# A change to a kernel

A Trainium2 kernel in Tile. Each change is traced through the code before it is run; then its result is given, and at the end why.

## The inputs

From the reference program:

~~~python
D_MODEL = 1024
BATCH = 1
SEQ = 256
DEPTH = 4
HEAD_DIM = 64
N_HEADS = D_MODEL // HEAD_DIM
SWA_KV_HEADS = max(1, N_HEADS // 8)
N_MIXERS = 3
SB_BLOCK = 128
MOBA_BLOCK = 256
MOBA_TOPK = 3
MOBA_QCHUNK = 16
SWA_WINDOW = 128
ROPE_THETA = 10000.0
D_FF = -(-8 * D_MODEL // (3 * 256)) * 256
EPS = 1e-6
kernel_name = "hybrid_sb_moba_swa_adaln_trunk"
_drawn_inputs = setup_inputs
def setup_inputs(seed: int = 0) -> dict:
    key = jax.random.key(seed)
    ks = jax.random.split(key, 20)
    d = D_MODEL
    hd = N_HEADS * HEAD_DIM
    n_sb, n_moba, n_swa = (DEPTH + 2) // 3, (DEPTH + 1) // 3, DEPTH // 3
    def nrm(k, shape, scale):
        return jax.random.normal(k, shape, jnp.float32) * scale
    return {
        "x": nrm(ks[0], (BATCH, SEQ, d), 1.0),
        "c": nrm(ks[1], (BATCH, d), 1.0),
        "ada_w": nrm(ks[2], (DEPTH, d, 6 * d), 0.5 * d ** -0.5),
        "ada_b": nrm(ks[3], (DEPTH, 6 * d), 0.02),
        "norm_gain": 1.0 + nrm(ks[4], (DEPTH, 2, d), 0.02),
        "ffn_w_gate": nrm(ks[5], (DEPTH, d, D_FF), d ** -0.5),
        "ffn_w_up": nrm(ks[6], (DEPTH, d, D_FF), d ** -0.5),
        "ffn_w_down": nrm(ks[7], (DEPTH, D_FF, d), D_FF ** -0.5),
        "sb_w_in": nrm(ks[8], (n_sb, d, 3 * hd), d ** -0.5),
        "sb_w_out": nrm(ks[9], (n_sb, hd, d), hd ** -0.5),
        "moba_w_in": nrm(ks[10], (n_moba, d, 3 * hd), d ** -0.5),
        "moba_qk_gain": 1.0 + nrm(ks[11], (n_moba, 2, HEAD_DIM), 0.02),
        "moba_w_out": nrm(ks[12], (n_moba, hd, d), hd ** -0.5),
        "swa_w_in": nrm(ks[13], (n_swa, d, (N_HEADS + 2 * SWA_KV_HEADS) * HEAD_DIM), d ** -0.5),
        "swa_qk_gain": 1.0 + nrm(ks[14], (n_swa, 2, HEAD_DIM), 0.02),
        "swa_sinks": nrm(ks[15], (n_swa, N_HEADS), 0.5),
        "swa_w_out": nrm(ks[16], (n_swa, hd, d), hd ** -0.5),
    }
def setup_inputs(seed=0):
    import zlib
    import numpy as np
    out = dict(_drawn_inputs(seed))
    spreads = {}
    factors = {'norm_gain': 4.028, 'moba_qk_gain': 8.0, 'swa_qk_gain': 8.0, 'swa_sinks': 200.0}
    for name, (base, spread) in spreads.items():
        noise = np.random.default_rng([zlib.crc32(name.encode()), seed]).standard_normal(out[name].shape)
        drawn = base * np.exp(spread * noise) if base else spread * noise
        out[name] = __import__('jax').numpy.asarray(drawn.astype(out[name].dtype))
    for name, factor in factors.items():
        out[name] = (out[name] * factor).astype(out[name].dtype)
    return out
~~~

## The kernel

This version passes the check below.

~~~python
from contextlib import ExitStack
import numpy as np
import concourse.bass as bass
import concourse.tile as tile
from concourse import mybir
from concourse._compat import with_exitstack
F32 = mybir.dt.float32
F32R = mybir.dt.float32r
BF16 = mybir.dt.bfloat16
AF = mybir.ActivationFunctionType
ALU = mybir.AluOpType
AX = mybir.AxisListType
PSUM = bass.MemoryType.PSUM
P = 128
D = 1024
S = 256
KT = D // P
DEPTH = 4
NH = 16
HD = 64
DFF = 2816
FT = DFF // P
EPS = 1e-6
CH = 2048
NEG = -1.0e30
QK_SCALE = HD ** -0.5
LOG_EXP = "natural_log_exp_and_others"
SILU = "silu_and_others"
MIX = [i % 3 for i in range(DEPTH)]
MOD_ORDER = (
    [(c, k) for k in range(KT) for c in (1, 0)]
    + [(2, k) for k in range(KT)]
    + [(c, k) for k in range(KT) for c in (4, 3)]
    + [(5, k) for k in range(KT)]
)
OUT_HELD = 4
ADA_LAG = 200
W_LAG = 30
MIXER_ADA = {3: 20}
LATE = [3, 1000, 1000, 1000]
FFN_ADA = [20, 20, 14, 0]
SX = S + 2
def n_chunks(kind):
    return {0: 4 + 8 + 4, 1: 4 + 8 + 4, 2: 4 + 1 + 4}[kind] + FT + FT // 2
@with_exitstack
def trunk(ctx: ExitStack, tc, wst, ada, xin, cin, small0, small1, masks, qkg, sinks, ropec, out, depth=DEPTH):
    nc = tc.nc
    sb = lambda name, bufs: ctx.enter_context(tc.tile_pool(name=name, bufs=bufs))
    cpool = sb("const", 1)
    rawp = sb("raw", 5)
    hip = sb("whi", 3)
    lop = sb("wlo", 3)
    xpool = sb("x", 1)
    hpool = sb("h", 1)
    apool = sb("act", 22)
    opool = sb("tmp", 2)
    small = sb("small", 2)
    pp = ctx.enter_context(tc.tile_pool(name="ps", bufs=1, space=PSUM))
    PBUFS = {"pj": 1, "wo": 2, "z": 2, "at": 2, "o": 1}
    def ptile(tag):
        return pp.tile([P, 512], F32, tag=tag, name=f"ps_{tag}", bufs=PBUFS[tag])
    def atile(dt, name):
        return apool.tile([P, 512], dt, tag="act", name=name)
    total_w = sum(n_chunks(MIX[l]) for l in range(depth))
    layer_w = [n_chunks(MIX[l]) for l in range(depth)]
    N_ADA = len(MOD_ORDER) // 2
    events = []
    queue = [("a", l, i) for l in range(depth) for i in range(N_ADA)]
    w = 0
    for l in range(depth):
        n_att = layer_w[l] - FT - FT // 2
        done = 0
        if l == 0:
            for i in range(KT):
                events += [queue.pop(0), ("w", w)]
                w += 1
            done = w
        for slots, last in ((n_att - done, (l, MIXER_ADA.get(l, 20))), (FT + FT // 2, (l + 1, FFN_ADA[l]))):
            n_ada = sum(e[1:] < last for e in queue)
            for i in range(slots):
                events.append(("w", w))
                w += 1
                at = lambda i: min(n_ada, max(i * n_ada // slots, min(4, i))) if slots > FT else n_ada * i * (i + LATE[l]) // (slots * (slots + LATE[l]))
                for _ in range(at(i + 1) - at(i)):
                    events.append(queue.pop(0))
    assert not queue
    w_event = {e[1]: n for n, e in enumerate(events) if e[0] == "w"}
    a_event = {(e[1], e[2]): n for n, e in enumerate(events) if e[0] == "a"}
    raws = {}
    split = {}
    mods = {}
    state = {"dma": 0, "prep": 0, "after": {}}
    cact = cpool.tile([P, D], F32, name="cact")
    def follow(a, b):
        tc.add_manual_dep(
            b.ins, a.ins.name,
            mybir.DependencyInfo(mybir.DependencyClass.NoSync, mybir.DependencyReason.DATA),
            reason="table set order",
        )
    def filler(engine, ins):
        if engine in state["after"]:
            follow(state["after"][engine], ins)
    def issue(n):
        while state["dma"] <= min(n, len(events) - 1):
            e = events[state["dma"]]
            t = rawp.tile([P, CH], F32, tag="raw", name="raw")
            src = wst[e[1]] if e[0] == "w" else ada[e[1] * N_ADA + e[2]]
            nc.sync.dma_start(t, src)
            raws[state["dma"]] = t
            state["dma"] += 1
    def mod_at(l, c, k):
        i = MOD_ORDER.index((c, k))
        if not (l == 0 and i < 2 * KT):
            i = MOD_ORDER.index((c, KT - 1))
        prep(a_event[(l, i // 2)])
        return mod_col(l, c, k)
    def mod_col(l, c, k):
        return mods[l][:, c * KT + k : c * KT + k + 1]
    def ada_chunk(l, i, raw):
        if l not in mods:
            mods[l] = small.tile([P, 48], F32, tag="mod", name="mod")
        m = mods[l]
        for j in range(2):
            c, k = MOD_ORDER[2 * i + j]
            filler("v", nc.vector.scalar_tensor_tensor(
                raw[:, j * D : (j + 1) * D], raw[:, j * D : (j + 1) * D], 1.0, cact,
                ALU.mult, ALU.mult, accum_out=mod_col(l, c, k),
            ))
        cks = [MOD_ORDER[2 * i], MOD_ORDER[2 * i + 1]]
        if l == 0 and i < KT:
            k = cks[0][1]
            both = lambda a: a.rearrange("p (c k) -> p c k", c=2)[:, :, k]
            nc.vector.tensor_add(both(m[:, : 2 * KT]), both(m[:, : 2 * KT]), both(adab_sb[:, : 2 * KT]))
            sc = mod_col(l, 1, k)
            nc.vector.scalar_tensor_tensor(sc, sc, 1.0, gain_sb[:, k : k + 1], ALU.add, ALU.mult)
            todo = []
        elif cks[1][1] == KT - 1:
            todo = [(c, 0, KT) for c in sorted({c for c, _ in cks})]
        else:
            todo = []
        for c, k, n in todo:
            sl = slice(c * KT + k, c * KT + k + n)
            bsl = slice(l * 48 + sl.start, l * 48 + sl.stop)
            nc.vector.tensor_add(m[:, sl], m[:, sl], adab_sb[:, bsl])
            if c in (1, 4):
                g0 = (l * 2 + (c == 4)) * KT + k
                nc.vector.scalar_tensor_tensor(
                    m[:, sl], m[:, sl], 1.0, gain_sb[:, g0 : g0 + n], ALU.add, ALU.mult
                )
    def prep(n):
        n = min(n, len(events) - 1)
        while state["prep"] <= n:
            i = state["prep"]
            issue(i)
            e, raw = events[i], raws.pop(i)
            if e[0] == "a":
                with tc.high_priority(-ADA_LAG):
                    ada_chunk(e[1], e[2], raw)
            else:
                hi = hip.tile([P, CH], F32R, tag="hi", name="hi")
                lo = lop.tile([P, CH], F32R, tag="lo", name="lo")
                with tc.high_priority(-W_LAG):
                    H = CH // 2
                    for j in range(2):
                        cols = slice(j * H, (j + 1) * H)
                        filler("s", nc.scalar.copy(hi[:, cols], raw[:, cols]))
                        filler("v", nc.vector.tensor_sub(lo[:, cols], raw[:, cols], hi[:, cols].bitcast(F32)))
                split[e[1]] = (hi, lo)
            state["prep"] += 1
            issue(i + 4)
    def need(wi, ahead=2):
        prep(w_event[min(wi + ahead, total_w - 1)])
        return split[wi]
    crow = cpool.tile([1, D], F32, name="crow")
    nc.sync.dma_start(crow, cin)
    early = cpool.tile([P, DEPTH * 64], F32, name="early")
    nc.sync.dma_start(early, small0)
    adab_sb = early[:, 0 : DEPTH * 48]
    gain_sb = early[:, DEPTH * 48 :]
    xall = xpool.tile([P, KT * S], F32, name="x")
    for i in range(0, KT * S, 512):
        nc.sync.dma_start(xall[:, i : i + 512], xin[:, i : i + 512])
    xT = [xall[:, k * S : (k + 1) * S] for k in range(KT)]
    issue(3)
    ident = cpool.tile([P, P], F32, name="ident")
    identb = cpool.tile([P, P], BF16, name="identb")
    mask_b = cpool.tile([P, 3 * P], BF16, name="maskb")
    causal_b, window_b, strict_b = mask_b[:, 0:P], mask_b[:, 0 : 2 * P], mask_b[:, 2 * P :]
    sink_sb = cpool.tile([P, NH], F32, name="sinks")
    mean_w = cpool.tile([P, P], F32, name="meanw")
    nc.vector.memset(mean_w, 1.0 / D)
    ones = cpool.tile([1, P], F32, name="ones")
    nc.vector.memset(ones, 1.0)
    eps_t = cpool.tile([P, 1], F32, name="eps")
    nc.vector.memset(eps_t, EPS)
    part = None
    for i in range(0, KT * S, 512):
        sq = opool.tile([P, 512], F32, tag="e", name="sq0", bufs=3)
        state["after"]["s"] = nc.scalar.activation(sq, xall[:, i : i + 512], AF.Square)
        if part is not None:
            state["after"]["v"] = nc.vector.tensor_add(sq, sq, part)
        part = sq
    state["after"]["v"] = nc.vector.tensor_add(part[:, :S], part[:, :S], part[:, S:])
    acc = {"p": ptile("at")}
    nc.tensor.matmul(acc["p"][:, :S], mean_w, part[:, :S], start=True, stop=True)
    tables = {"users": [], "load": None}
    for n in range(2):
        ps = ptile("z")
        cols = slice(n * 512, (n + 1) * 512)
        nc.tensor.matmul(ps, ones, crow[:, cols], start=True, stop=True)
        tables["users"].append(nc.scalar.activation(cact[:, cols], ps, AF.Silu))
    def table_set(name):
        tables["load"] = nc.scalar.preload_act_table_set(name)
        for u in tables["users"]:
            follow(u, tables["load"])
        tables["users"] = []
    def uses_table(ins):
        if tables["load"] is not None:
            follow(tables["load"], ins)
        tables["users"].append(ins)
        return ins
    def sumsq(k, on_pe=False):
        sq = opool.tile([P, S], F32, tag="sq", name="sq", bufs=3)
        if k == KT - 1:
            nc.vector.tensor_mul(sq, xT[k], xT[k])
        else:
            nc.scalar.activation(sq, xT[k], AF.Square)
        if on_pe:
            if k == 0:
                acc["p"] = ptile("at")
            acc["m"] = nc.tensor.matmul(acc["p"][:, :S], mean_w, sq, start=k == 0, stop=k == KT - 1)
            return
        if k == 0:
            acc["t"] = sq
        elif k < KT - 1:
            a = opool.tile([P, S], F32, tag="sqa", name="sqa")
            nc.vector.tensor_add(a, acc["t"], sq)
            acc["t"] = a
        if k == KT - 2:
            acc["p"] = ptile("at")
            nc.tensor.matmul(acc["p"][:, :S], mean_w, acc["t"], start=True, stop=False)
        if k == KT - 1:
            acc["m"] = nc.tensor.matmul(acc["p"][:, :S], mean_w, sq, start=False, stop=True)
    hx = {}
    def scaled(l, sub, k):
        c_scale, c_shift = (1, 0) if sub == 0 else (4, 3)
        a, b = mod_at(l, c_scale, k), mod_at(l, c_shift, k)
        hi = hpool.tile([P, SX], F32R, tag=f"hh{k}", name="hxh")
        lo = hpool.tile([P, SX], F32R, tag=f"hl{k}", name="hxl")
        nc.scalar.activation(hi[:, :S], xT[k], AF.Identity, scale=a)
        nc.vector.scalar_tensor_tensor(lo[:, :S], xT[k], a, hi[:, :S].bitcast(F32), ALU.mult, ALU.subtract)
        b2 = b.to_broadcast([P, 2])
        nc.vector.tensor_copy(hi[:, S:], b2)
        nc.vector.tensor_sub(lo[:, S:], b2, hi[:, S:].bitcast(F32))
        hx[k] = (hi, lo)
    def norm(l, sub, wi=None, tags=None):
        c_scale, c_shift = (1, 0) if sub == 0 else (4, 3)
        rstd = opool.tile([P, S], F32, tag="rstd", name="rstd", bufs=1)
        if sub == 0:
            table_set(LOG_EXP)
        uses_table(nc.scalar.activation(rstd, acc["p"][:, :S], AF.Ln, bias=eps_t))
        uses_table(nc.scalar.activation(rstd, rstd, AF.Exp, scale=-0.5))
        if wi is not None:
            whi, wlo = need(wi)
            banks = [ptile(t) for t in tags]
            for k in range(KT):
                for j in range(2):
                    cols = slice(k * S + j * P, k * S + (j + 1) * P)
                    mm3(banks[j][:, :SX], whi[:, cols], wlo[:, cols], *hx[k], k == 0, k == KT - 1)
        hh, hl = [], []
        for k in range(KT):
            t = opool.tile([P, S], F32, tag="ht", name="ht")
            nc.vector.scalar_tensor_tensor(t, xT[k], mod_at(l, c_scale, k), rstd, ALU.mult, ALU.mult)
            hi = hpool.tile([P, SX], F32R, tag=f"hh{k}", name="hh")[:, :S]
            lo = hpool.tile([P, SX], F32R, tag=f"hl{k}", name="hl")[:, :S]
            if k == 0:
                ins_hi = nc.vector.tensor_scalar_add(hi, t, mod_at(l, c_shift, k))
            else:
                ins_hi = nc.scalar.activation(hi, t, AF.Identity, bias=mod_at(l, c_shift, k))
            ins_lo = nc.vector.scalar_tensor_tensor(
                lo, t, mod_at(l, c_shift, k), hi.bitcast(F32), ALU.add, ALU.subtract
            )
            hh.append(hi)
            hl.append(lo)
            last = {"s": ins_hi, "v": ins_lo}
        if sub == 1:
            tables["users"].append(last["s"])
            table_set(SILU)
        state["after"] = {} if (l, sub) == (0, 0) else last
        if wi is None:
            return hh, hl
        shift = small.tile([P, 2], F32, tag="wsh", name="wsh")
        y = opool.tile([P, 512], F32, tag="e", name="wx", bufs=3)
        for j in range(2):
            nc.vector.tensor_mul(y[:, j * S : (j + 1) * S], banks[j][:, :S], rstd)
            nc.vector.tensor_copy(shift[:, j : j + 1], banks[j][:, S : S + 1])
        return hh, hl, [(y[:, j * S : (j + 1) * S], shift[:, j : j + 1]) for j in range(2)]
    def mm3(ps, whi, wlo, ahi, alo, start, stop):
        first = nc.tensor.matmul(ps, whi, ahi, start=start, stop=False, skip_group_check=True)
        nc.tensor.matmul(ps, whi, alo, start=False, stop=False, skip_group_check=True)
        nc.tensor.matmul(ps, wlo, ahi, start=False, stop=stop, skip_group_check=True)
        return first
    def tt3(ps, hhi, hlo, whi, wlo, start, stop):
        nc.tensor.matmul(ps, hhi, whi, start=start, stop=False, skip_group_check=True)
        nc.tensor.matmul(ps, hhi, wlo, start=False, stop=False, skip_group_check=True)
        nc.tensor.matmul(ps, hlo, whi, start=False, stop=stop, skip_group_check=True)
    def residual(l, c_gate, dt, ps):
        nc.vector.scalar_tensor_tensor(xT[dt], ps, mod_at(l, c_gate, dt), xT[dt], ALU.mult, ALU.add)
        sumsq(dt, c_gate == 2)
        scaled(*((l, 1) if c_gate == 2 else (l + 1, 0)), dt)
    def wide_proj(wbase, hh, hl, tags):
        ps = [[ptile(tags[0]), ptile(tags[1])], [ptile(tags[2]), ptile(tags[3])]]
        for c in range(4):
            whi, wlo = need(wbase + c)
            for kk in range(2):
                k = 2 * c + kk
                for j in range(2):
                    tok = slice(j * P, (j + 1) * P)
                    for n in range(2):
                        cols = slice(kk * D + n * 512, kk * D + (n + 1) * 512)
                        tt3(ps[j][n], hh[k][:, tok], hl[k][:, tok], whi[:, cols], wlo[:, cols], k == 0, k == KT - 1)
        return ps
    def half_proj(wbase, hh, hl, tags):
        ps = [ptile(tags[0]), ptile(tags[1])]
        for j in range(2):
            for c in range(2):
                whi, wlo = need(wbase + c, 2 - c)
                tok = slice(j * P, (j + 1) * P)
                for kk in range(4):
                    k = 4 * c + kk
                    cols = slice(kk * 512, (kk + 1) * 512)
                    tt3(ps[j], hh[k][:, tok], hl[k][:, tok], whi[:, cols], wlo[:, cols], k == 0, k == KT - 1)
        return ps
    def quarter_proj(wi, hh, hl, tags):
        ps = [ptile(tags[0]), ptile(tags[1])]
        whi, wlo = need(wi)
        for j in range(2):
            tok = slice(j * P, (j + 1) * P)
            for k in range(KT):
                cols = slice(k * S, (k + 1) * S)
                tt3(ps[j][:, :S], hh[k][:, tok], hl[k][:, tok], whi[:, cols], wlo[:, cols], k == 0, k == KT - 1)
        return ps
    def evac_v(ps):
        v = [[None, None], [None, None]]
        for j in range(2):
            for n in range(2):
                v[j][n] = atile(F32, "v")
                nc.scalar.copy(v[j][n], ps[j][n])
        return v
    def v_of(v, j, h):
        return v[j][h // 8][:, (h % 8) * HD : (h % 8 + 1) * HD]
    oT = {}
    def apply_v(pair, a_tiles, vf):
        po = ptile("o")
        ats = []
        for hh_ in range(2):
            a = a_tiles[hh_]
            pt = ptile("at")
            for b in range(3):
                blk = slice(b * P, (b + 1) * P)
                nc.tensor.transpose(pt[:, blk], a[:, blk], ident)
            at = opool.tile([P, 384], F32, tag="aT", name="aT", bufs=3)
            nc.scalar.copy(at, pt[:, :384])
            ats.append(at)
        for hh_ in range(2):
            h = 2 * pair + hh_
            rows = slice(hh_ * HD, (hh_ + 1) * HD)
            at = ats[hh_]
            nc.tensor.matmul(po[rows, 0:S], vf(1, h), at[:, P : 3 * P], start=True, stop=False, skip_group_check=True)
            last = nc.tensor.matmul(po[rows, 0:P], vf(0, h), at[:, 0:P], start=False, stop=True, skip_group_check=True)
        if pair % 2 == 0:
            oT["hi", pair // 2] = atile(F32R, "oth")
            oT["lo", pair // 2] = atile(F32R, "otl")
        cols = slice((pair % 2) * S, (pair % 2 + 1) * S)
        hi, lo = oT["hi", pair // 2][:, cols], oT["lo", pair // 2][:, cols]
        nc.scalar.copy(hi, po[:, :S])
        nc.vector.tensor_sub(lo, po[:, :S], hi.bitcast(F32))
        return last
    def o_of(part, k):
        return oT[part, k // 2][:, (k % 2) * S : (k % 2 + 1) * S]
    def out_proj(l, wbase, last_step):
        def part(reg, c, j, ks, first=None):
            whi, wlo = need(wbase + c, 3 - c if c < 2 else 2)
            for k in ks:
                cols = slice(k * S + j * P, k * S + (j + 1) * P)
                ins = mm3(reg, whi[:, cols], wlo[:, cols], o_of("hi", k), o_of("lo", k), k == 0 and first is not False, k == KT - 1)
                if first is not None and first is not False:
                    follow(first, ins)
        banks = [ptile("wo"), ptile("wo")]
        regs = [banks[dt // 2][:, (dt % 2) * S : (dt % 2 + 1) * S] for dt in range(4)]
        for k in range(KT - 1):
            for dt in range(2 if k >= OUT_HELD else 4):
                part(regs[dt], dt // 2, dt % 2, (k,), False if dt % 2 else None)
        last = last_step()
        for k in range(OUT_HELD, KT - 1):
            for dt in (2, 3):
                part(regs[dt], 1, dt % 2, (k,), last)
        for dt in range(4):
            part(regs[dt], dt // 2, dt % 2, (KT - 1,))
        for dt in range(4):
            residual(l, 2, dt, regs[dt])
        for dt, tag in zip(range(4, KT), ("pj", "z", "z", "o")):
            reg = ptile(tag)[:, :S]
            part(reg, dt // 2, dt % 2, range(KT), last)
            residual(l, 2, dt, reg)
    def scores(ps, q, k, rows, mask, diag):
        nc.tensor.matmul(ps[:, 0:S], q[rows, 0:P], k[rows, 0:S], start=True, stop=False, skip_group_check=True)
        nc.tensor.matmul(ps[:, S : S + P], q[rows, P:S], k[rows, P:S], start=False, stop=False, skip_group_check=True)
        nc.tensor.matmul(ps[:, 0 : mask.shape[1]], identb, mask, start=False, stop=True, skip_group_check=True)
        nc.tensor.matmul(ps[:, S : S + P], identb, diag, start=False, stop=True, skip_group_check=True)
    def sb_layer(l, wbase):
        qk = {}
        at = {}
        first = l == 0
        if first:
            hh, hl = norm(l, 0)
            late_constants()
        else:
            hh, hl, wx = norm(l, 0, wbase, ("z", "z"))
        def evac_qk(p, ps):
            t = opool.tile([P, 512], F32, tag="qkT", name="qkT", bufs=4)
            nc.scalar.activation(t[:, 0:S], ps[:, 0:S], AF.Copy, scale=QK_SCALE)
            nc.scalar.copy(t[:, S : 2 * S], ps[:, S : 2 * S])
            qk[p] = t
        def front_0():
            pq = [ptile(t) for t in ("pj", "z", "z", "at")]
            pv = [[ptile("wo"), ptile("wo")], [ptile("o"), ptile("at")]]
            for k in range(KT):
                whi, wlo = need(wbase + k)
                for j in range(2):
                    tok = slice(j * P, (j + 1) * P)
                    for n in range(2):
                        cols = slice(n * 512, (n + 1) * 512)
                        tt3(pv[j][n], hh[k][:, tok], hl[k][:, tok], whi[:, cols], wlo[:, cols], k == 0, k == KT - 1)
                for p in range(4):
                    for j in range(2):
                        cols = slice(D + p * S + j * P, D + p * S + (j + 1) * P)
                        mm3(pq[p][:, j * S : (j + 1) * S], whi[:, cols], wlo[:, cols], hh[k], hl[k], k == 0 and j == 0, k == KT - 1)
            for p in range(4):
                evac_qk(p, pq[p])
            return pv
        def front_n():
            (q, qb), (k, kb) = wx
            nc.vector.tensor_scalar_mul(qb, qb, QK_SCALE)
            qk[0] = opool.tile([P, 512], F32, tag="qkT", name="qkT", bufs=4)
            nc.scalar.activation(qk[0][:, 0:S], q, AF.Identity, scale=QK_SCALE, bias=qb)
            nc.scalar.activation(qk[0][:, S : 2 * S], k, AF.Identity, bias=kb)
            return wide_proj(wbase + 1, hh, hl, ("at", "wo", "wo", "o"))
        v = evac_v(front_0() if first else front_n())
        ahead = 4 if first else 1
        open_proj = {}
        def proj(p, j):
            whi, wlo = need(wbase + 4 + p)
            if j == 0:
                open_proj[p] = ptile("pj")
            ps = open_proj[p]
            for k in range(KT):
                cols = slice(k * S + j * P, k * S + (j + 1) * P)
                mm3(ps[:, j * S : (j + 1) * S], whi[:, cols], wlo[:, cols], hh[k], hl[k], k == 0, k == KT - 1)
            if j == 1:
                evac_qk(p, open_proj.pop(p))
        def weights(p):
            t = qk.pop(p)
            tiles = []
            for hd in range(2):
                z = ptile("z")
                scores(z, t[:, 0:S], t[:, S : 2 * S], slice(hd * HD, (hd + 1) * HD), strict_b, strict_b)
                zz = z[:, 0:384]
                e = opool.tile([P, 512], F32, tag="e", name="e", bufs=3)[:, 0:384]
                nc.scalar.activation(e, zz, AF.Abs)
                nc.scalar.activation(e, e, AF.Exp, scale=-1.0)
                nc.scalar.activation(e, e, AF.Ln, bias=1.0)
                a = opool.tile([P, 384], F32, tag="a", name="a", bufs=4)
                nc.scalar.activation(a, zz, AF.Relu)
                for cols in (slice(0, S), slice(S, S + P)):
                    nc.vector.tensor_tensor_scan(a[:, cols], a[:, cols], e[:, cols], 0.0, ALU.add, ALU.add)
                nc.vector.tensor_sub(a, zz, a)
                nc.scalar.activation(a, a, AF.Exp)
                tiles.append(a)
            at[p] = tiles
        def finish(p):
            return apply_v(p, at.pop(p), lambda j, h: v_of(v, j, h))
        halves = [(p, j) for p in range(ahead, 8) for j in range(2)]
        for p in range(8):
            weights(p)
            for _ in range(2 if p == 0 or not first else 1):
                if halves:
                    proj(*halves.pop(0))
            if p:
                finish(p - 1)
        out_proj(l, wbase + 12, lambda: finish(7))
    def rope_tables(which):
        gt = opool.tile([P, 2, HD], F32, tag="qkg", name="qkg", bufs=1)
        nc.sync.dma_start(gt, qkg[which].unsqueeze(0).to_broadcast([P, 2, HD]))
        rc = atile(F32, "ropec")[:, 0 : 4 * HD].rearrange("p (j c d) -> p j c d", j=2, c=2)
        nc.sync.dma_start(rc, ropec)
        tab = atile(F32, "ropet").rearrange("p (j q c d) -> p j q c d", j=2, q=2, c=2)
        hf = HD // 2
        for qk in range(2):
            g = gt[:, qk, :]
            for j in range(2):
                nc.vector.tensor_mul(tab[:, j, qk, 0, :], rc[:, j, 0, :], g)
                nc.vector.tensor_mul(tab[:, j, qk, 1, 0:hf], rc[:, j, 1, 0:hf], g[:, hf:HD])
                nc.vector.tensor_mul(tab[:, j, qk, 1, hf:HD], rc[:, j, 1, hf:HD], g[:, 0:hf])
        return tab
    def rope(src, n, tab, j, qk, rstd):
        hf = HD // 2
        s3 = src.rearrange("p (h d) -> p h d", d=HD)
        sq = opool.tile([P, 512], F32, tag="e", name="rsq", bufs=3)
        sq3 = sq[:, : n * HD].rearrange("p (h d) -> p h d", d=HD)
        nc.scalar.activation(sq[:, : n * HD], src, AF.Square)
        ss = small.tile([P, 8], F32, tag="ss", name="ss")
        nc.vector.tensor_reduce(ss[:, :n], sq3, AX.X, ALU.add)
        y = atile(F32, "roped")
        y3 = y[:, : n * HD].rearrange("p (h d) -> p h d", d=HD)
        cos = tab[:, j, qk, 0, :].unsqueeze(1).to_broadcast([P, n, HD])
        nc.vector.tensor_mul(y3, s3, cos)
        for f in range(2):
            a, b = slice(f * hf, (f + 1) * hf), slice((1 - f) * hf, (2 - f) * hf)
            sn = tab[:, j, qk, 1, a].unsqueeze(1).to_broadcast([P, n, hf])
            nc.vector.tensor_mul(sq3[:, :, a], s3[:, :, b], sn)
        nc.vector.tensor_add(y3, y3, sq3)
        t = small.tile([P, 8], F32, tag="rst", name="rst")
        nc.vector.tensor_scalar(ss[:, :n], ss[:, :n], 1.0 / HD, EPS, ALU.mult, ALU.add)
        nc.scalar.activation(t[:, :n], ss[:, :n], AF.Ln)
        nc.scalar.activation(t[:, :n], t[:, :n], AF.Exp, scale=-0.5)
        u = small.tile([P, 8], F32, tag="rsu", name="rsu")
        nc.vector.tensor_mul(u[:, :n], ss[:, :n], t[:, :n])
        nc.vector.scalar_tensor_tensor(u[:, :n], u[:, :n], -0.5, t[:, :n], ALU.mult, ALU.mult)
        nc.vector.scalar_tensor_tensor(rstd, u[:, :n], 1.5, t[:, :n], ALU.add, ALU.mult)
        return y
    def softmax(p, q, kk, rows_k, qscale, mask, sink):
        tiles = []
        for hd in range(2):
            h = 2 * p + hd
            rows = slice(hd * HD, (hd + 1) * HD)
            z = ptile("z")
            scores(z, q, kk, rows, mask, causal_b)
            mx = small.tile([P, 2], F32, tag="mx", name="mx")
            nc.vector.tensor_reduce(mx[:, 0:1], z[:, 0:S], AX.X, ALU.max)
            nc.vector.tensor_reduce(mx[:, 1:2], z[:, S : S + P], AX.X, ALU.max)
            sc = qscale[:, :, h]
            nb = small.tile([P, 2], F32, tag="nb", name="nb")
            es = None
            if sink is None:
                nc.vector.scalar_tensor_tensor(nb, mx, -1.0, sc, ALU.mult, ALU.mult)
            else:
                nc.vector.tensor_mul(mx, mx, sc)
                nc.vector.tensor_scalar(nb, mx, sink[:, h : h + 1], -1.0, ALU.max, ALU.mult)
                es = small.tile([P, 2], F32, tag="es", name="es")
                nc.scalar.activation(es, nb, AF.Exp, bias=sink[:, h : h + 1])
            a = opool.tile([P, 384], F32, tag="a", name="a", bufs=4)
            sm = small.tile([P, 2], F32, tag="sm", name="sm")
            nc.scalar.activation(a[:, 0:S], z[:, 0:S], AF.Exp, scale=sc[:, 0:1], bias=nb[:, 0:1], accum_out=sm[:, 0:1])
            nc.scalar.activation(a[:, S : S + P], z[:, S : S + P], AF.Exp, scale=sc[:, 1:2], bias=nb[:, 1:2], accum_out=sm[:, 1:2])
            if es is not None:
                nc.vector.tensor_add(sm, sm, es)
            nc.vector.reciprocal(sm, sm)
            nc.vector.tensor_scalar_mul(a[:, 0:S], a[:, 0:S], sm[:, 0:1])
            nc.scalar.activation(a[:, S : S + P], a[:, S : S + P], AF.Identity, scale=sm[:, 1:2])
            tiles.append(a)
        return tiles
    def transposed(srcs):
        pt = ptile("pj")
        for i, s in enumerate(srcs):
            nc.tensor.transpose(pt[:, i * P : (i + 1) * P], s, ident)
        return pt
    def back(wx):
        for y, b in wx:
            nc.scalar.activation(y, y, AF.Identity, bias=b)
        return transposed([y[:, j * P : (j + 1) * P] for j in range(2) for y, _ in wx])
    def moba_layer(l, wbase):
        hh, hl, wx = norm(l, 0, wbase, ("z", "z"))
        wbase += 1
        tab = rope_tables(0)
        qs = small.tile([P, 2, NH], F32, tag="qscale", name="qscale")
        q, k = {}, {}
        def rope_q(n, j, ps):
            r = small.tile([P, 8], F32, tag="rq", name="rq")
            q[j, n] = rope(ps, 8, tab, j, 0, r)
            nc.vector.tensor_scalar_mul(qs[:, j, 8 * n : 8 * n + 8], r, QK_SCALE)
        def rope_k(n, j, ps):
            r = small.tile([P, 8], F32, tag="rk", name="rk")
            y = rope(ps, 8, tab, j, 1, r)
            y3 = y.rearrange("p (h d) -> p h d", d=HD)
            nc.vector.tensor_mul(y3, y3, r.unsqueeze(2).to_broadcast([P, 8, HD]))
            k[j, n] = y
        at = {}
        qkT = {}
        def turn(p):
            n, cols = p // 4, slice((p % 4) * P, (p % 4 + 1) * P)
            pt = transposed([q[0, n][:, cols], q[1, n][:, cols], k[0, n][:, cols], k[1, n][:, cols]])
            qkT[p] = opool.tile([P, 512], F32, tag="qkT", name="qkT", bufs=4)
            nc.scalar.copy(qkT[p], pt)
        def weights(p):
            qk = qkT.pop(p)
            at[p] = softmax(p, qk[:, 0:S], qk[:, S : 2 * S], None, qs, causal_b, None)
        def finish(p):
            return apply_v(p, at.pop(p), v_head)
        def v_head(j, h):
            t, h = (va, h + 4 * j) if h < 4 else (vb[j], h - 4) if h < 12 else (vc, h - 12 + 4 * j)
            return t[:, h * HD : (h + 1) * HD]
        ps = wide_proj(wbase, hh, hl, ("pj", "wo", "wo", "o"))
        for j in range(2):
            rope_k(0, j, ps[j][1])
            rope_q(0, j, ps[j][0])
        va = atile(F32, "v")
        nc.scalar.copy(va, back(wx))
        ps = wide_proj(wbase + 4, hh, hl, ("z", "at", "z", "at"))
        for j in range(2):
            rope_k(1, j, ps[j][1])
            rope_q(1, j, ps[j][0])
        vb = []
        for ps in half_proj(wbase + 8, hh, hl, ("wo", "o")):
            vb.append(atile(F32, "v"))
            nc.scalar.copy(vb[-1], ps)
        vc = atile(F32, "v")
        for j, ps in enumerate(quarter_proj(wbase + 10, hh, hl, ("wo", "pj"))):
            nc.scalar.copy(vc[:, j * S : (j + 1) * S], ps[:, :S])
        for p in range(3):
            turn(p)
        for p in range(8):
            weights(p)
            if p:
                finish(p - 1)
            if p + 3 < 8:
                turn(p + 3)
        out_proj(l, wbase + 11, lambda: finish(7))
    def swa_layer(l, wbase):
        hh, hl, wx = norm(l, 0, wbase, ("z", "z"))
        tab = rope_tables(1)
        qs = small.tile([P, 2, NH], F32, tag="qscale", name="qscale")
        q = {}
        pb = back(wx)
        pkv = [pb[:, j * S : (j + 1) * S] for j in range(2)]
        vt = atile(F32, "vkv")
        kd = []
        for j in range(2):
            nc.scalar.copy(vt[:, j * P : (j + 1) * P], pkv[j][:, P:S])
            r = small.tile([P, 8], F32, tag="rk", name="rk")
            y = rope(pkv[j][:, 0:P], 2, tab, j, 1, r[:, 0:2])
            y3 = y[:, 0:P].rearrange("p (h d) -> p h d", d=HD)
            d = atile(F32, "kdup")
            d4 = d[:, 0:S].rearrange("p (h c d) -> p h c d", h=2, d=HD)
            for c in range(2):
                nc.vector.tensor_mul(d4[:, :, c, :], y3, r[:, 0:2].unsqueeze(2).to_broadcast([P, 2, HD]))
            kd.append(d)
        pt = transposed([kd[0][:, 0:P], kd[1][:, 0:P], kd[0][:, P:S], kd[1][:, P:S]])
        kT = atile(F32, "kTdup")
        nc.scalar.copy(kT, pt)
        def proj_q(n, tags):
            ps = half_proj(wbase + 1 + 2 * n, hh, hl, tags)
            for j in range(2):
                r = small.tile([P, 8], F32, tag="rq", name="rq")
                q[j, n] = rope(ps[j], 8, tab, j, 0, r)
                nc.vector.tensor_scalar_mul(qs[:, j, 8 * n : 8 * n + 8], r, QK_SCALE)
        at = {}
        qT = {}
        def turn(i):
            n = i // 2
            pt = transposed([q[j, n][:, (2 * (i % 2) + c) * P : (2 * (i % 2) + c + 1) * P] for c in range(2) for j in range(2)])
            t = opool.tile([P, 512], F32, tag="qkT", name="qkT", bufs=4)
            nc.scalar.copy(t, pt)
            qT[2 * i], qT[2 * i + 1] = t[:, 0:S], t[:, S : 2 * S]
        def weights(p):
            kk = kT[:, (p // 4) * S : (p // 4 + 1) * S]
            at[p] = softmax(p, qT.pop(p), kk, None, qs, window_b, sink_sb)
        def finish(p):
            return apply_v(p, at.pop(p), lambda j, h: vt[:, j * P + (h // 8) * HD : j * P + (h // 8 + 1) * HD])
        proj_q(0, ("wo", "wo"))
        turn(0)
        turn(1)
        weights(0)
        proj_q(1, ("at", "o"))
        turn(2)
        turn(3)
        for p in range(1, 8):
            weights(p)
            finish(p - 1)
        out_proj(l, wbase + 5, lambda: finish(7))
    def ffn(l, wbase):
        hh, hl, wx = norm(l, 1, wbase, ("wo", "wo"))
        ahi = [atile(F32R, "ahi") for _ in range(FT // 2)]
        alo = [atile(F32R, "alo") for _ in range(FT // 2)]
        tags = ["pj", "z", "z", "at"]
        def split_a(f, s):
            cols = slice((f % 2) * S, (f % 2 + 1) * S)
            hi, lo = ahi[f // 2][:, cols], alo[f // 2][:, cols]
            nc.scalar.copy(hi, s)
            nc.vector.tensor_sub(lo, s, hi.bitcast(F32))
        def evac(f, ps):
            s = opool.tile([P, S], F32, tag="e", name="silu", bufs=3)
            uses_table(nc.scalar.activation(s, ps[:, 0:S], AF.Silu))
            nc.vector.tensor_mul(s, s, ps[:, S : 2 * S])
            split_a(f, s)
        (g, gb), (u, ub) = wx
        uses_table(nc.scalar.activation(g, g, AF.Silu, bias=gb))
        nc.vector.scalar_tensor_tensor(g, u, ub, g, ALU.add, ALU.mult)
        split_a(0, g)
        banks = [ptile(tags[1]), ptile(tags[2])]
        ws = [need(wbase + 1, 1), need(wbase + 2, 0)]
        for k in range(KT):
            for c in range(2):
                for j in range(2):
                    cols = slice(k * S + j * P, k * S + (j + 1) * P)
                    mm3(banks[c][:, j * S : (j + 1) * S], ws[c][0][:, cols], ws[c][1][:, cols], hh[k], hl[k], k == 0 and j == 0, k == KT - 1)
        for c in range(2):
            evac(c + 1, banks[c])
        for f in range(3, FT):
            whi, wlo = need(wbase + f)
            ps = ptile(tags[f % 4])
            for j in range(2):
                for k in range(KT):
                    cols = slice(k * S + j * P, k * S + (j + 1) * P)
                    mm3(ps[:, j * S : (j + 1) * S], whi[:, cols], wlo[:, cols], hh[k], hl[k], k == 0, k == KT - 1)
            evac(f, ps)
        for dt in range(KT):
            ps = ptile("wo")
            for k in range(FT):
                i = dt * FT + k
                whi, wlo = need(wbase + FT + i // 16)
                cols = slice((i % 16) * P, (i % 16 + 1) * P)
                half = slice((k % 2) * S, (k % 2 + 1) * S)
                mm3(ps[:, :S], whi[:, cols], wlo[:, cols], ahi[k // 2][:, half], alo[k // 2][:, half], k == 0, k == FT - 1)
            if l + 1 < depth:
                residual(l, 5, dt, ps[:, :S])
            else:
                nc.vector.scalar_tensor_tensor(xT[dt], ps[:, :S], mod_at(l, 5, dt), xT[dt], ALU.mult, ALU.add)
                nc.sync.dma_start(out[dt], xT[dt])
    def late_constants():
        nc.sync.dma_start(ident, small1)
        mraw = opool.tile([P, 512], F32, tag="qkT", name="mraw", bufs=4)
        nc.sync.dma_start(mraw[:, : 3 * P], masks)
        nc.vector.tensor_copy(identb, ident)
        nc.vector.tensor_copy(mask_b, mraw[:, : 3 * P])
        nc.sync.dma_start(sink_sb, sinks.to_broadcast([P, NH]))
    prep(3)
    wbase = 0
    for l in range(depth):
        (sb_layer, moba_layer, swa_layer)[MIX[l]](l, wbase)
        wbase += layer_w[l] - FT - FT // 2
        ffn(l, wbase)
        wbase += FT + FT // 2
def _k_major(w, ks):
    n = w.shape[1]
    t = w.reshape(-1, ks, P, n).transpose(0, 2, 1, 3)
    return t.reshape(t.shape[0], P, ks * n)
def _weights(inp, depth=DEPTH):
    out = []
    for l in range(depth):
        kind, j = l % 3, l // 3
        pair = lambda w, p: w[:, np.r_[p * P : (p + 1) * P, D + p * P : D + (p + 1) * P]]
        if kind == 0:
            w = inp["sb_w_in"][j]
            if l == 0:
                out += list(_k_major(np.concatenate([w[:, 2 * D :]] + [pair(w, p) for p in range(4)], 1), 1))
            else:
                out += list(_k_major(pair(w, 0), KT)) + list(_k_major(w[:, 2 * D :], 2))
            for p in range(4 if l == 0 else 1, 8):
                out += list(_k_major(pair(w, p), KT))
            wo = inp["sb_w_out"][j]
        elif kind == 1:
            w = inp["moba_w_in"][j]
            out += list(_k_major(w[:, 2 * D : 2 * D + S], KT))
            for n in range(2):
                out += list(_k_major(w[:, np.r_[n * 512 : n * 512 + 512, D + n * 512 : D + n * 512 + 512]], 2))
            out += list(_k_major(w[:, 2 * D + S : 3 * D - S], 4))
            out += list(_k_major(w[:, 3 * D - S :], KT))
            wo = inp["moba_w_out"][j]
        else:
            w = inp["swa_w_in"][j]
            out += list(_k_major(w[:, D:], KT))
            out += list(_k_major(w[:, :512], 4))
            out += list(_k_major(w[:, 512:D], 4))
            wo = inp["swa_w_out"][j]
        for c in range(4):
            out += list(_k_major(wo[:, c * S : (c + 1) * S], KT))
        for f in range(FT):
            gu = np.concatenate([inp[n][l][:, f * P : (f + 1) * P] for n in ("ffn_w_gate", "ffn_w_up")], 1)
            out += list(_k_major(gu, KT))
        dn = inp["ffn_w_down"][l].reshape(FT, P, KT, P).transpose(2, 0, 1, 3).reshape(FT // 2, 16, P, P)
        out += list(dn.transpose(0, 2, 1, 3).reshape(FT // 2, P, CH))
    return np.ascontiguousarray(np.stack(out))
def _arrays(inp, depth=DEPTH):
    arr = {}
    arr["wst"] = _weights(inp, depth)
    aw = []
    for l in range(depth):
        tiles = inp["ada_w"][l].T.reshape(6, KT, P, D)
        for i in range(0, len(MOD_ORDER), 2):
            aw.append(np.concatenate([tiles[MOD_ORDER[i]], tiles[MOD_ORDER[i + 1]]], 1))
    arr["ada"] = np.ascontiguousarray(np.stack(aw))
    arr["xin"] = np.ascontiguousarray(inp["x"][0, ::-1].T.reshape(KT, P, S).transpose(1, 0, 2).reshape(P, KT * S))
    arr["cin"] = np.ascontiguousarray(inp["c"].reshape(1, D))
    adab = inp["ada_b"].reshape(DEPTH * 48, P).T
    gain = inp["norm_gain"].reshape(DEPTH * 2 * KT, P).T
    arr["small0"] = np.ascontiguousarray(np.concatenate([adab, gain], 1))
    arr["qkg"] = np.ascontiguousarray(np.concatenate([inp["moba_qk_gain"], inp["swa_qk_gain"]], 0))
    arr["sinks"] = np.ascontiguousarray(inp["swa_sinks"].reshape(1, NH))
    f32 = np.float32
    inv = f32(1.0) / (f32(10000.0) ** (np.arange(0, HD, 2, dtype=f32) / f32(HD)))
    ang = (np.arange(S, dtype=f32)[::-1, None] * inv[None, :]).astype(f32)
    cos, sin = np.cos(ang).astype(f32), np.sin(ang).astype(f32)
    tab = np.stack([np.concatenate([cos, cos], 1), np.concatenate([-sin, sin], 1)], 1)
    arr["ropec"] = np.ascontiguousarray(tab.reshape(2, P, 2, HD).transpose(1, 0, 2, 3))
    r, c = np.arange(P)[:, None], np.arange(P)[None, :]
    eye = (r == c).astype(f32)
    causal = np.where(c >= r, 0.0, NEG).astype(f32)
    window = np.where(c < r, 0.0, NEG).astype(f32)
    strict = np.where(c > r, 0.0, NEG).astype(f32)
    arr["small1"] = eye
    arr["masks"] = np.concatenate([causal, window, strict], 1)
    return arr
_NAMES = ["wst", "ada", "xin", "cin", "small0", "small1", "masks", "qkg", "sinks", "ropec"]
def kernel(**inputs):
    import concourse.bacc as bacc
    from concourse.bass_utils import run_bass_kernel_spmd
    arrays = _arrays({k: np.asarray(v) for k, v in inputs.items()})
    nc = bacc.Bacc("TRN2", target_bir_lowering=False, num_devices=1)
    args = [
        nc.dram_tensor(n, arrays[n].shape, mybir.dt.from_np(arrays[n].dtype), kind="ExternalInput").ap() for n in _NAMES
    ]
    args.append(nc.dram_tensor("out", (KT, P, S), F32, kind="ExternalOutput").ap())
    with tile.TileContext(nc) as tc:
        trunk(tc, *args)
    r = run_bass_kernel_spmd(nc, [arrays], core_ids=[0])
    got = r.results[0]["out"]
    return np.ascontiguousarray(got.reshape(D, S).T[::-1])[None]
~~~

## The check

Each version is built for the chip and then run in the instruction-level simulator with its race detector on. The run must end, and the outputs must be finite and agree with the reference within bounds. A version can fail by a data race, a semaphore race, a deadlock, NaN or inf, wrong values, a read of memory that it has not written, or a refusal by the build. The simulator fills memory that was never written with NaN and refuses most reads of bytes that still belong to an earlier tile. Tile gives a tile its slot at its first write; tiles of one tag take their slots in the order in which the code first writes them, while other ready work may be reordered; a deadlock over slots is found when the kernel is built.

## Change 1, to the kernel above

~~~diff
--- before.py
+++ after.py
@@ -37,6 +37,9 @@
 ADA_LAG = 200
 W_LAG = 30
 MIXER_ADA = {3: 20}
+ADA_FROM = 2
+ADA_TO = [33, 33, 33, 20]
+FILL = [2, 2, 2, 1, 0, 0, 0, 0]
 LATE = [3, 1000, 1000, 1000]
 FFN_ADA = [20, 20, 14, 0]
 SX = S + 2
@@ -80,7 +83,7 @@
             for i in range(slots):
                 events.append(("w", w))
                 w += 1
-                at = lambda i: min(n_ada, max(i * n_ada // slots, min(4, i))) if slots > FT else n_ada * i * (i + LATE[l]) // (slots * (slots + LATE[l]))
+                at = lambda i: min(n_ada, n_ada * max(0, i - ADA_FROM) // (ADA_TO[l] - ADA_FROM)) if slots > FT else n_ada * i * (i + LATE[l]) // (slots * (slots + LATE[l]))
                 for _ in range(at(i + 1) - at(i)):
                     events.append(queue.pop(0))
     assert not queue
@@ -320,9 +323,9 @@
                         cols = slice(kk * D + n * 512, kk * D + (n + 1) * 512)
                         tt3(ps[j][n], hh[k][:, tok], hl[k][:, tok], whi[:, cols], wlo[:, cols], k == 0, k == KT - 1)
         return ps
-    def half_proj(wbase, hh, hl, tags):
-        ps = [ptile(tags[0]), ptile(tags[1])]
-        for j in range(2):
+    def half_proj(wbase, hh, hl, tags, js=(0, 1)):
+        ps = {j: ptile(tags[j]) for j in js}
+        for j in js:
             for c in range(2):
                 whi, wlo = need(wbase + c, 2 - c)
                 tok = slice(j * P, (j + 1) * P)
@@ -330,7 +333,7 @@
                     k = 4 * c + kk
                     cols = slice(kk * 512, (kk + 1) * 512)
                     tt3(ps[j], hh[k][:, tok], hl[k][:, tok], whi[:, cols], wlo[:, cols], k == 0, k == KT - 1)
-        return ps
+        return [ps[j] for j in js]
     def quarter_proj(wi, hh, hl, tags):
         ps = [ptile(tags[0]), ptile(tags[1])]
         whi, wlo = need(wi)
@@ -598,33 +601,37 @@
         def finish(p):
             return apply_v(p, at.pop(p), v_head)
         def v_head(j, h):
-            t, h = (va, h + 4 * j) if h < 4 else (vb[j], h - 4) if h < 12 else (vc, h - 12 + 4 * j)
+            t, h = (va, h + 4 * j) if h < 4 else (vb[j], h - 4) if h < 12 else (vc[0], h - 12 + 4 * j)
             return t[:, h * HD : (h + 1) * HD]
-        ps = wide_proj(wbase, hh, hl, ("pj", "wo", "wo", "o"))
-        for j in range(2):
-            rope_k(0, j, ps[j][1])
-            rope_q(0, j, ps[j][0])
+        def half(rope_to, n, wi, tags, js=(0, 1)):
+            for j in js:
+                rope_to(n, j, half_proj(wi, hh, hl, tags, (j,))[0])
+        half(rope_k, 0, wbase, ("wo", "wo"))
+        half(rope_q, 0, wbase + 2, ("pj", "o"))
         va = atile(F32, "v")
         nc.scalar.copy(va, back(wx))
-        ps = wide_proj(wbase + 4, hh, hl, ("z", "at", "z", "at"))
-        for j in range(2):
-            rope_k(1, j, ps[j][1])
-            rope_q(1, j, ps[j][0])
-        vb = []
-        for ps in half_proj(wbase + 8, hh, hl, ("wo", "o")):
+        vb, vc = [], []
+        wo = ("wo", "wo")
+        def v_mid(j):
             vb.append(atile(F32, "v"))
-            nc.scalar.copy(vb[-1], ps)
-        vc = atile(F32, "v")
-        for j, ps in enumerate(quarter_proj(wbase + 10, hh, hl, ("wo", "pj"))):
-            nc.scalar.copy(vc[:, j * S : (j + 1) * S], ps[:, :S])
-        for p in range(3):
-            turn(p)
+            nc.scalar.copy(vb[j], half_proj(wbase + 4, hh, hl, wo, (j,))[0])
+        def v_end():
+            vc.append(atile(F32, "v"))
+            for j, ps in enumerate(quarter_proj(wbase + 10, hh, hl, wo)):
+                nc.scalar.copy(vc[0][:, j * S : (j + 1) * S], ps[:, :S])
+        more = [lambda j=j: v_mid(j) for j in range(2)]
+        more += [lambda f=f, i=i, j=j: half(f, 1, wbase + i, wo, (j,)) for f, i in ((rope_k, 6), (rope_q, 8)) for j in range(2)]
+        more += [v_end]
+        turn(0)
+        turn(1)
         for p in range(8):
             weights(p)
+            for _ in range(FILL[p]):
+                more.pop(0)()
             if p:
                 finish(p - 1)
-            if p + 3 < 8:
-                turn(p + 3)
+            if p + 2 < 8:
+                turn(p + 2)
         out_proj(l, wbase + 11, lambda: finish(7))
     def swa_layer(l, wbase):
         hh, hl, wx = norm(l, 0, wbase, ("z", "z"))
@@ -762,9 +769,8 @@
         elif kind == 1:
             w = inp["moba_w_in"][j]
             out += list(_k_major(w[:, 2 * D : 2 * D + S], KT))
-            for n in range(2):
-                out += list(_k_major(w[:, np.r_[n * 512 : n * 512 + 512, D + n * 512 : D + n * 512 + 512]], 2))
-            out += list(_k_major(w[:, 2 * D + S : 3 * D - S], 4))
+            for c in (D, 0, 2 * D + S, D + 512, 512):
+                out += list(_k_major(w[:, c : c + 512], 4))
             out += list(_k_major(w[:, 3 * D - S :], KT))
             wo = inp["moba_w_out"][j]
         else:
~~~

### Trace

1. The hunks in order.
 - Constants `ADA_FROM`, `ADA_TO`, `FILL` are added.
 - `at` in the event builder changes its formula for `slots > FT`, that is the 33 FFN slots. This moves modulation chunks among weight chunks and touches tags `raw`, `hi`, `lo`, `mod`.
 - `half_proj` takes `js` and allocates only those PSUM tiles.
 - `moba_layer` replaces two `wide_proj` calls by half projections, and runs V-mid, K1, Q1 and V-end inside the pair loop. It touches PSUM tags `wo`, `pj`, `o`, SBUF tags `act`, `e`, `a`, `qkT`, and the lookahead of `turn`.
 - `_weights` reorders the MoBA input weights into five 512-column groups.

2. Event counts. Does every queue entry leave? For l=0 and 1 the FFN phase has chunks 20..23 of layer l plus 0..19 of l+1, so n_ada=24. `at(0)`=0, `at(2)`=0, `at(3)`=24*1//31=0, `at(17)`=24*15//31=11, `at(33)`=24*31//31=24. For l=2, n_ada=18 and `at(33)`=18. For l=3, n_ada=4, and the divisor 18 gives `at(20)`=4, capped after that by `min`. The function never falls, so `assert not queue` holds.

3. Can a modulation chunk now come so late that `mod_at` forces `prep` past three weight chunks, needing a `hi` slot still held by a later reader? MOD_ORDER puts gate c=5 in chunks 20..23, and c=1,0 in chunks 0..7. The first `residual(l, 5, 0)` follows `need(wbase + FT + 21 // 16)`, which has prepared through local weight 23+2=25.
 - It asks for the 4th FFN chunk, and `scaled(l + 1, 0, 0)` asks for the 12th.
 - l=0,1: 24*(i-1)//31 reaches 12 at i=17, so the chunk follows weight 17.
 - l=2: 18*(i-1)//31 reaches 12 at i=22, so it follows weight 22.
 - l=3: 4*(i-1)//18 reaches 4 at i=19.
 All lie before weight 25, so `mod_at` prepares nothing beyond it. Chunks 12..19 (c=4,3) for the FFN norm remain in the mixer phase, whose branch is unchanged for 8, 16 or 9 slots.

4. Tag `mod` has 2 slots. `mods[l+1]` is first written in FFN l, and the tile two layers older had its last reader in `residual(l-1, 5, 7)`, which is earlier. This closes.

5. Weight layout against index. The stream is now: V first 256 (one chunk), then `(D, 0, 2 * D + S, D + 512, 512)` with ks=4, two chunks each of [128, 2048], then V last 256, then four output chunks: 1+10+1+4=16, equal to `n_chunks(1)`. After `wbase += 1`: K0 at 0,1; Q0 at 2,3; V-mid (columns 2304..2815) at 4,5; K1 at 6,7; Q1 at 8,9; V-end (2816..3071) at 10; output at 11. The calls use `wbase`, `wbase + 2`, `+ 4`, `+ 6`, `+ 8`, `+ 10`, `+ 11`. They agree. `half_proj` reads k=4c+kk at columns kk*512, matching `_k_major(..., 4)`.

6. `hi`/`lo` slots, 3 each. `half_proj` with `js=(0,)` calls `need(w, 2)` and `need(w+1, 1)`: prepared through w+2, three tiles. The j=1 call asks for the same, so nothing is added between the two. Next half: `need(w+2, 2)` prepares w+3 and w+4, which take the slots of w and w+1; their last readers, the j=1 matmuls, are already written. `weights`, `finish` and `turn` call neither `need` nor `mod_at`. V-end prepares 10..12, with 8 and 9 finished. No cycle appears.

7. Order of production in the pair loop. `more` has 2+4+1=7 entries and FILL sums to 7.
 - p=0: `weights(0)`, V-mid 0 and 1, `turn(2)`.
 - p=1: `weights(1)`, K1 for j=0,1, `finish(0)` (heads 0,1 from `va`), `turn(3)`.
 - p=2: `weights(2)`, Q1 for j=0,1, `finish(1)`, `turn(4)`. Are all of q[0,1], q[1,1], k[0,1], k[1,1] present? Yes, K1 and Q1 precede it.
 - p=3: V-end, `finish(2)` reads heads 4,5 from `vb`, written at p=0.
 - p=4: `weights(4)` reads `qs` for heads 8,9, written at p=2.
 - p=7: `finish(6)` reads `vc[0]`, filled at p=3; last, `finish(7)` in `out_proj`.
 The lambdas bind f, i, j by default arguments, and `wbase` does not change afterwards. `vb.append` runs in order j=0, 1 before `vb[j]`.

8. PSUM. K0 uses the two `wo` banks, Q0 `pj` then `o`, and `back` then takes `pj` after the rope of Q0 j=0 has read it. Every later half uses `wo`, whose two slots are released by the preceding copy or rope. `quarter_proj` takes both `wo` together; neither is held by attention, which uses `z`, `at`, `o`, `pj`. Each half owns a bank with its own `start` at k=0. The Trainium skill's PSUM page warns that a second first_mm in a shared bank and quadrant would clear another open group's bits; here no two halves share a bank.

9. SBUF slots. `act` has 22: the table now lives until Q1. Counting all at once: table 1, V 4, q and k 8, oT 8, in all 21, plus `ropec`, which ends before the first rope, so even the overestimate fits. Tag `e` (3): `wx` is held across four ropes, each taking one `rsq` that is released within its rope. Slots come from a free pool, so two are left for the ropes, and `back` ends `wx`. Tag `a` (4): pairs p and p-1, as `finish(p-1)` precedes `weights(p+1)`. `qkT`: at most three live.

10. Do `hh`/`hl` survive into p=3? Tags `hh{k}` have one slot, and the next writer is `scaled` in `out_proj`, after `quarter_proj`, so it waits for those readers. Activation tables: Ln and Exp of the late ropes come while LOG_EXP is set; the SILU load follows the last normalised output of norm 1, which depends on every head. The operands of `rope` keep one PSUM input per VectorE instruction, the limit the PSUM page of the Trainium skill gives.

11. `swa_layer` calls `half_proj` with the default `js`; the dict is built in order j=0,1 and a list returns, so `ps[j]` is right.

12. Weighing. No step left a fault. The riskiest new access is `turn(4)` with `weights(4)` reading Q1 and `qs` made inside the loop, closed by `FILL[2]` emptying both Q1 halves before `turn(p + 2)`. Next is the later modulation schedule, closed by weight 22 against prepared weight 25. The forecast is a pass.

Verdict before the run: it passes the check (chance of passing: 90 in 100).

### Result

The version passed the check.

## Why change 1 passed

A near version deadlocked:

~~~text
DeadlockException: Deadlock detected!
Tile hi_14082 (needed by I-14084, InstTensorCopy from kernel.py::166) is waiting for a slot of tag 'hi' (without tag= or offset=, a tile's tag is its name) of pool 'whi' (bufs=3); all of that tag's slots are held by hi_13988, hi_14044, hi_14074.
Tile ps_wo_14198 (needed by I-14199, InstMatmult from kernel.py::299) is waiting for a slot of tag 'wo' of pool 'ps' (bufs=2); all of that tag's slots are held by ps_wo_13987, ps_wo_14129.
[cut]
~~~

From that version to this one (the hunks that bear on the fault; 4 others are left out):

~~~diff
--- before.py
+++ after.py
@@ -38,4 +38,7 @@
 W_LAG = 30
 MIXER_ADA = {3: 20}
+ADA_FROM = 2
+ADA_TO = [33, 33, 33, 20]
+FILL = [2, 2, 2, 1, 0, 0, 0, 0]
 LATE = [3, 1000, 1000, 1000]
 FFN_ADA = [20, 20, 14, 0]
@@ -81,5 +84,5 @@
                 events.append(("w", w))
                 w += 1
-                at = lambda i: n_ada * max(0, i - 5) // (slots - 5) if slots > FT else n_ada * i * (i + LATE[l]) // (slots * (slots + LATE[l]))
+                at = lambda i: min(n_ada, n_ada * max(0, i - ADA_FROM) // (ADA_TO[l] - ADA_FROM)) if slots > FT else n_ada * i * (i + LATE[l]) // (slots * (slots + LATE[l]))
                 for _ in range(at(i + 1) - at(i)):
                     events.append(queue.pop(0))
~~~

The place that decides between the two versions is the last layer's first down-projection residual. `need(wbase + FT + i // 16)` has prepared FFN weights through 25, and `mod_at` must then reach the last of four modulation chunks.

With `ADA_TO[3]` equal to 20, `at(20)` is 4, so that chunk follows weight 19 and `mod_at` prepares no weight early.

The near version's `n_ada * max(0, i - 5) // (slots - 5)` gives 4 only at i=33, after weight 32. The residual then needs weights 26 to 28 split into `hi` and `lo` first, because the chunk's `raw` tile is written after those of weights 26 to 32 and that tag has five slots.

The ids fit, by inference: `hi_13988`, `hi_14044` and `hi_14074` are weights 24, 25 and 26, and `hi_14082` is 27. Weight 24 is still read by the first four steps of dt=2, whose bank is `ps_wo_14198`. Both `wo` slots are held by dt=0 and dt=1, whose residuals wait for the late chunk. From `ps_wo_14129` to `ps_wo_14198` is 69: 66 matmuls, the tile, the residual and the output DMA, which only the last layer has.

The rule, from the code and message: a chunk forced by `mod_at` may not lie so far behind weights needing `hi` and `lo` slots whose pending readers themselves wait for that chunk that its `raw` tile needs a slot that those weights still hold. The earlier passing kernel had `min(4, i)`, which placed these four chunks by weight 3.

On a chip. No chip run of this version is shown, and a pass in the simulator leaves that open.

The trace in hindsight. Step 3 decided it: the l=3 chunk follows weight 19, against 25 prepared.

Step 3 is false in "Chunks 12..19 (c=4,3) for the FFN norm remain in the mixer phase". `FFN_ADA` puts them in the preceding FFN for layers 1 and 2, and 12 and 13 for layer 3; only layer 0 has all eight in its mixer.

Step 6 is false in "V-end prepares 10..12": `need(wbase + 8, 2)` has already prepared 10, so V-end adds 11 and 12.

Step 5 is false in "equal to `n_chunks(1)`": that function adds `FT + FT // 2` and returns 49, of which the mixer's part is the 16 counted.

None of these alters the outcome. The result settles slots, weight order and values for this run. Step 12 ranks `turn(4)` above the schedule, while the near version failed on the schedule.

To carry over. When a change moves where modulation chunks sit among weight chunks, compute for each layer, the last included, the weight after which the chunk forced by `mod_at` falls, and compare it with the last weight already prepared at that call.
